# A change to a kernel

A Trainium2 kernel in Tile. Each change is traced through the code before it is run; then its result is given, and at the end why.

## The inputs

From the reference program:

~~~python
D_MODEL = 1024
BATCH = 1
SEQ = 512
DEPTH = 1
GRID_W = 64
CTX_LEN = 256
F32 = jnp.float32
NORM_EPS = 1e-6
HG_HEADS = 4
HG_HEAD_DIM = 128
HG_WIDTH = HG_HEADS * HG_HEAD_DIM
HG_CHUNK = 32
HG_EXP_CLIP = 30.0
AT_HEADS = 8
AT_KV_HEADS = 2
AT_HEAD_DIM = 64
AT_GROUP = AT_HEADS // AT_KV_HEADS
AT_Q_BLOCK = 128
ROPE_THETA = 10000.0
HY_WIDTH = 512
HY_EMB_DIM = 33
HY_BANDS = (HY_EMB_DIM - 1) // 2
HY_FILTER_WIDTH = 64
HY_INNER = 2
HY_FAST_DECAY = 0.3
HY_SLOW_DECAY = 1.5
HY_TARGET = 1e-2
D_FF = 2816
SPLIT_SIZES = (HG_WIDTH, HG_WIDTH, HG_WIDTH, HG_WIDTH, HG_WIDTH,
               AT_HEADS * AT_HEAD_DIM, AT_KV_HEADS * AT_HEAD_DIM, AT_KV_HEADS * AT_HEAD_DIM,
               3 * HY_WIDTH, 3 * D_MODEL)
D_IN = sum(SPLIT_SIZES)
SPLIT_POINTS = tuple(sum(SPLIT_SIZES[:i + 1]) for i in range(len(SPLIT_SIZES) - 1))
kernel_name = "hybrid_dit_hgrn2_gqa_hyena_ctxprefix"
~~~

The reference program's inputs, by name, type and shape:

~~~text
x: float32 [1, 512, 1024]
c: float32 [1, 1024]
ctx: float32 [1, 256, 1024]
c_ctx: float32 [1024]
w_ada: float32 [1, 1024, 6144]
b_ada: float32 [1, 6144]
g_pre_mix: float32 [1, 1024]
g_post_mix: float32 [1, 1024]
g_pre_ffn: float32 [1, 1024]
g_post_ffn: float32 [1, 1024]
w_in: float32 [1, 1024, 7936]
hg_lower_bounds: float32 [1, 2, 512]
hg_norm: float32 [1, 128]
q_norm: float32 [1, 64]
k_norm: float32 [1, 64]
hy_conv_w: float32 [1, 3, 1536]
hy_conv_b: float32 [1, 1536]
hy_w1: float32 [1, 33, 64]
hy_b1: float32 [1, 64]
hy_wi: float32 [1, 2, 64, 64]
hy_bi: float32 [1, 2, 64]
hy_freq: float32 [1, 64]
hy_w_last: float32 [1, 64, 1024]
hy_bias: float32 [1, 512]
w_oa: float32 [1, 512, 1024]
w_ob: float32 [1, 512, 1024]
w_oc: float32 [1, 512, 1024]
w_out: float32 [1, 1024, 1024]
w_up: float32 [1, 1024, 5632]
ffn_conv_w: float32 [1, 3, 5632]
ffn_conv_b: float32 [1, 5632]
w_down: float32 [1, 2816, 1024]
~~~

## The kernel

This version passes the check below. Parts that the changes do not touch are left out, as marked.

~~~python
import math
from contextlib import ExitStack
import numpy as np
import concourse.bacc as bacc
import concourse.bass as bass
import concourse.tile as tile
from concourse import mybir
from concourse.bass import AP
from concourse.bass_utils import run_bass_kernel_spmd
F32 = mybir.dt.float32
F32R = mybir.dt.float32r
U8 = mybir.dt.uint8
AF = mybir.ActivationFunctionType
ALU = mybir.AluOpType
PSUM = bass.MemoryType.PSUM
MUL, ADD, SUB = ALU.mult, ALU.add, ALU.subtract
D = 1024
T = 512
TC = 256
NK = T + TC
KT = D // 128
D_FF = 2816
NFF = D_FF // 128
EPS = 1e-6
C_ID, C_ONE, C_KVB, C_Q2, C_OV, C_WK, C_NWK, C_WKS, C_EPS, C_NH, NCONST = (
    0, 128, 384, 512, 516, 518, 520, 522, 524, 525, 557)
V_BADA, V_G, V_LB, V_HGN, V_QN, V_KN, V_HYC, V_HYB, V_FFN, NVEC = (
    0, 48, 80, 88, 89, 90, 91, 139, 143, 319)
HG_LEVEL = 2.8
HG_CHUNK = 1.0
HG_CHAIN = 2.4
ADA_AT = list(range(1, 28)) + list(range(90, 107, 2))
MERGE = "aaA" * 4 + "ccC" * 4 + "b" * 8 + "B" * 4
NET = (1, 3, 5, 7)
NORMED = 1.4
SCALED = 1.4
POW = 2.2
HX = 0.8
HX_AT = 2.2
EARLY = [-4, -1, 1, 2]
RESID = [-4, -3, -2, -1]
AT_EXP = 4.2
AT_PROB = 6.0
AT_SPLIT = 1.6
GATE = {"a": 4864, "b": 5888, "c": 6912}
class Buf:
    def __init__(self, ap, page=None, at=0, n=0):
        self.ap, self.page, self.at, self.n = ap, page, at, n
    def __getitem__(self, key):
        return self.ap[key]
    @property
    def r(self):
        return self.ap.bitcast(F32R)
    def v(self, off, dims, parts=None):
        a = self.ap if parts is None else self.ap[parts]
        return AP(a.tensor, a.offset + off, [list(a.ap[0])] + [list(d) for d in dims])
    def vr(self, off, dims):
        return self.v(off, dims).bitcast(F32R)
class Wide:
    def __init__(self, bufs, size):
        self.bufs, self.size = bufs, size
    def __getitem__(self, key):
        s = key[1]
        return self.bufs[s.start // self.size].r[:, s.start % self.size:(s.stop - 1) % self.size + 1]
class Page:
    def __init__(self, pool, tag, units):
        self.pool, self.tag, self.units = pool, tag, units
        self.kind, self.tile = None, None
        self.used = [False] * units
        self.free_at = [0] * units
class Arena:
    UNIT = 256
    def __init__(self):
        self.pages = []
        self.clock = 1
    def add(self, pool, sizes):
        new = [Page(pool, f"{pool.name}{i}", n // self.UNIT) for i, n in enumerate(sizes)]
        self.pages += new
        return new
    def remove(self, pages):
        for p in pages:
            assert not any(p.used)
            self.pages.remove(p)
    def has(self, cols, n):
        k = cols // self.UNIT
        return sum(p.units == k and not any(p.used) for p in self.pages) >= n
    def alloc(self, cols, kind="f"):
        k = -(-cols // self.UNIT)
        best = None
        for p in self.pages:
# ... lines 91 to 102 left out
        if best is None:
            free = {x: sum(u.used.count(False) for u in self.pages if u.kind == x or not any(u.used)) for x in "fr"}
            raise MemoryError(f"{cols} columns of {kind}; free units {free}")
        _, p, s = best
        if p.tile is None or p.kind != kind:
            p.kind = kind
            p.tile = p.pool.tile([128, p.units * self.UNIT], F32, tag=p.tag, name=p.tag)
        for i in range(s, s + k):
            p.used[i] = True
        a = s * self.UNIT
        return Buf(p.tile[:, a:a + cols], p, s, k)
    def free(self, *bufs):
        for b in bufs:
            if isinstance(b, (list, tuple)):
                self.free(*b)
                continue
            self.clock += 1
            for i in range(b.at, b.at + b.n):
                assert b.page.used[i]
                b.page.used[i] = False
                b.page.free_at[i] = self.clock
class Mixer:
    def __init__(self, nc, tc, sb, pool, resize, ps, const, vec, masks, i, o):
        self.nc, self.tc, self.sb, self.ps = nc, tc, sb, ps
        self.const, self.vec, self.masks = const, vec, masks
        self.i, self.o = i, o
        self.pool, self.resize = pool, resize
        self.dense_bank = 0
        self.dbanks = [0, 1]
        self.comp_bank = 0
        self.ahead, self.slots, self.reserve = 1, [], 0
        self.jobs_done, self.bank_free, self.ada_at = 0, False, ()
        self.rslot = 0
        self.pin, self.last_pe, self.work, self.time = False, None, 0.0, 0.0
    def A(self, cols=512):
        return self.sb.alloc(cols)
    def R(self, cols=512):
        return self.sb.alloc(cols, "r")
    def reserved(self):
        self.reserve -= 1
        return self.A(1024)
    def free(self, *b):
        self.sb.free(*b)
    def bank(self, n=1):
        return self.ps[:, n * 512:(n + 1) * 512]
    def dbank(self):
        self.dense_bank += 1
        return Buf(self.bank(self.dbanks[self.dense_bank % len(self.dbanks)]))
    def cbank(self):
        self.comp_bank += 1
        return Buf(self.bank(self.cbanks[self.comp_bank % len(self.cbanks)]))
    def split(self, h, l, x, scale=None, engine=None):
        e = engine or self.nc.vector
        self.nc.scalar.activation(h, x, AF.Copy, scale=1.0 if scale is None else scale)
        hf = h.bitcast(F32)
        if scale is None:
            e.tensor_tensor(l, x, hf, op=SUB)
        else:
            e.scalar_tensor_tensor(l, x, scale, hf, op0=MUL, op1=SUB)
    def raw(self):
        self.rslot += 1
        return self.w["raw"][self.rslot % len(self.w["raw"])]
# ... lines 165 to 181 left out
    def done(self, w):
        if not self.slots:
            for x in w:
                self.free(x.bufs)
    def on_pe(self, ins, cycles):
        self.work += cycles / 2400.0
        if self.pin:
            if self.last_pe is not None:
                self.tc.add_manual_dep(ins.ins, self.last_pe.name, mybir.DependencyInfo(mybir.DependencyClass.NoSync, mybir.DependencyReason.DATA), reason="order")
            self.last_pe = ins.ins
    def mm(self, out, w, x, start, stop):
        n = int(np.prod(x.shape[1:]))
        self.on_pe(self.nc.tensor.matmul(out, w, x, start=start, stop=stop), max(n, 64) * (1 if x.dtype == F32R else 4))
    def transpose(self, out, x):
        self.on_pe(self.nc.tensor.transpose(out, x, self.cv(C_ID, 128)), 256)
    def passes(self, out, wh, wl, xh, xl, start, stop):
        self.mm(out, wh, xh, start, False)
        self.mm(out, wh, xl, False, False)
        self.mm(out, wl, xh, False, stop)
    def dense_(self, out, w, x, kts, k0=0, start=True, stop=True):
        wh, wl = w
        for k in range(kts):
            s = slice((k0 + k) * 128, (k0 + k + 1) * 128)
            xh, xl = x[k]
            self.passes(out, wh[:, s], wl[:, s], xh, xl, start and k == 0, stop and k == kts - 1)
            yield 0
    def dense(self, *args, **kw):
        for _ in self.dense_(*args, **kw):
            pass
    def weave(self, streams):
        t, state = self.time, [[g, 0.0, None] for g in streams]
        while state:
            for st in state:
                if st[2] is not None and st[2]():
                    st[2], st[1] = None, max(t, st[1])
            run = next((st for st in state if st[2] is None and st[1] <= t), None)
            if run is None:
                free = [st[1] for st in state if st[2] is None]
                assert free, "every stream waits"
                t = min(free)
                continue
            before, self.time = self.work, t
            r = next(run[0], False)
            t += self.work - before
            if r is False:
                state.remove(run)
            elif callable(r):
# ... lines 229 to 231 left out
    def stream(self, jobs):
        jobs, queue = iter(jobs), []
        while True:
            while len(queue) <= self.ahead:
                job = next(jobs, None)
# ... lines 237 to 248 left out
    def cv(self, c0, n=1, p=128):
        return self.const[:p, c0:c0 + n]
    def vv(self, c0, n=1, p=128):
        return self.vec[:p, c0:c0 + n]
    def sin(self, out, arg, tmp, p):
# ... lines 254 to 258 left out
        v.tensor_scalar(tmp, arg, 1 / (2 * math.pi), magic, op0=MUL, op1=ADD)
        v.tensor_scalar(tmp, tmp, magic, None, op0=SUB)
        for c in (c1, c2, c3):
            v.scalar_tensor_tensor(arg, tmp, -c, arg, op0=MUL, op1=ADD)
        lim = 3.1415925
        v.tensor_scalar(arg, arg, lim, -lim, op0=ALU.min, op1=ALU.max)
        self.nc.scalar.activation(out, arg, AF.Sin)
    def load_tables(self, src):
        t = [self.R(1024) for _ in range(4)]
        for k in range(4):
            self.nc.gpsimd.dma_start(t[k].r, src[:, k * 1024:(k + 1) * 1024])
        return t
    def table(self, t, kind, blk, c0, n):
        o = kind % 2 * 512 + blk * 256 + c0
        return t[kind // 2].r[:, o:o + n], t[2 + kind // 2].r[:, o:o + n]
    def filter_net(self):
        nc, i = self.nc, self.i
        sm, z = self.A(512), self.A(512)
        nc.sync.dma_start(sm[:64, :196], i["hy_small"])
        nc.sync.dma_start(z[:33, :], i["zT"])
        h = None
        arg, tmp = self.A(512), self.A(512)
        for l in range(3):
            yield 9.0
            ps = self.cbank()
            src = z[:33, :] if l == 0 else h[:64, :]
            wt = sm[:33, :64] if l == 0 else sm[:64, 64 * l:64 * l + 64]
            self.mm(ps[:64, :], wt, src, True, True)
            nc.vector.tensor_scalar(arg[:64, :], ps[:64, :], sm[:64, 192 + l:193 + l], sm[:64, 195:196], op0=ADD, op1=MUL)
            h2 = self.A(512)
            self.sin(h2[:64, :], arg[:64, :], tmp[:64, :], 64)
            if h is not None:
                self.free(h)
            h = h2
        self.free(sm, z, arg, tmp)
        self.fh = h
    def filters(self):
        nc, i = self.nc, self.i
        h = self.fh
        wl = self.A(1024)
        nc.scalar.dma_start(wl[:64, :], i["hy_w_last"])
        decay = [self.A(512) for _ in range(4)]
        for k in range(4):
            nc.scalar.dma_start(decay[k][:], i["decay"][:, k * 512:(k + 1) * 512])
        self.fwd = self.load_tables(i["fwd"])
        ws = self.A(1024)
        nc.vector.tensor_tensor(ws[:64, :512], wl[:64, :512], wl[:64, 512:], op=ADD)
        nc.vector.tensor_tensor(ws[:64, 512:], wl[:64, :512], wl[:64, 512:], op=SUB)
        self.free(wl)
        K = self.K = {n: [self.A(512) for _ in range(2)] for n in ("cp", "cm", "sp", "sm")}
        self.Krow = self.A(1024)
        yield 8.0
        def taps(half):
            hs = []
            for par in range(2):
                for mc in range(2):
                    ps = self.cbank()
                    st = h.v(2 * 128 * mc + par, [(2, 128)], slice(0, 64))
                    self.mm(ps[:], st, ws[:64, 512 * half:512 * half + 512], True, True)
                    ch = par * 2 + mc
                    x, hh, ll = self.A(512), self.R(512), self.R(512)
                    nc.vector.tensor_tensor(x[:], ps[:], decay[ch][:], op=MUL)
                    self.split(hh.r, ll.r, x[:])
                    hs.append((hh, ll))
                    self.free(x)
                    yield 0.5
            return hs
        for half in range(2):
            hs = yield from taps(half)
            yield 2.0
            wc = C_WK if half == 0 else C_WKS
            for kc in range(2):
                pe, po = self.cbank(), self.cbank()
                for par, ps in ((0, pe), (1, po)):
                    self.dft(ps[:], [(hh.r, ll.r) for hh, ll in hs], 2 * half + par, par, kc)
                e = self.A(512)
                nc.scalar.activation(e[:], pe[:], AF.Copy, scale=self.cv(wc + kc))
                a, b = ("cp", "cm") if half == 0 else ("sp", "sm")
                for ch in range(2):
                    cs, ks = slice(ch * 256, ch * 256 + 256), slice(kc * 256, kc * 256 + 256)
                    nc.vector.scalar_tensor_tensor(K[a][ch][:, ks], po[:, cs], self.cv(wc + kc), e[:, cs], op0=MUL, op1=ADD)
                    if half == 0:
                        nc.vector.scalar_tensor_tensor(K[b][ch][:, ks], po[:, cs], self.cv(C_NWK + kc), e[:, cs], op0=MUL, op1=ADD)
                    else:
                        nc.vector.scalar_tensor_tensor(K[b][ch][:, ks], po[:, cs], self.cv(wc + kc), e[:, cs], op0=MUL, op1=SUB)
                if half == 1:
                    if kc == 0:
                        nc.scalar.activation(self.Krow[0:1, 512:], po[0:1, :], AF.Copy, scale=2.0 / 1024)
                self.free(e)
                yield 0.6
            if half == 0:
                ps = self.cbank()
                for mc in range(2):
                    th, _ = self.table(self.fwd, 2, mc, 0, 1)
                    hh, ll = hs[mc]
                    self.mm(ps[0:1, :], th, hh.r, mc == 0, False)
                    self.mm(ps[0:1, :], th, ll.r, False, mc == 1)
                nc.scalar.activation(self.Krow[0:1, :512], ps[0:1, :], AF.Copy, scale=2.0 / 1024)
            for p in hs:
                self.free(p)
        self.free(h, ws, decay)
    def dft(self, out, src, kind, par, kc):
        for mc in range(2):
            th, tl = self.table(self.fwd, kind, mc, kc * 128, 128)
            xh, xl = src[par * 2 + mc]
            self.passes(out, th, tl, xh, xl, mc == 0, mc == 1)
    def ada(self, out, w, row, junk):
        self.nc.vector.scalar_tensor_tensor(junk, w, 1.0, row, op0=MUL, op1=MUL, accum_out=out)
    def norm(self, xt, n):
        nc, v = self.nc, self.nc.vector
        accs = [self.A(n) for _ in range(2)]
        for k in range(KT):
            acc, e = accs[k % 2], (nc.gpsimd, v)[k % 2]
            if k < 2:
                nc.scalar.activation(acc[:], xt[k], AF.Square)
            else:
                sq = self.A(n)
                nc.scalar.activation(sq[:], xt[k], AF.Square)
                e.tensor_tensor(acc[:], acc[:], sq[:], op=ADD)
                self.free(sq)
        rb = self.rstd(accs, C_ONE, 1.0 / D, n)
        rs = self.A(n)
        nc.scalar.activation(rs[:], rb[:, :n], AF.Copy)
        for k in range(KT):
            nc.gpsimd.tensor_tensor(xt[k], xt[k], rs[:], op=MUL)
        self.free(accs, rs)
    def mods_of(self, m, ft, w, row, junk=None):
        v = self.nc.vector
        for part in range(2):
            c = 8 * part + ft
            self.ada(m[:, c:c + 1], w[part], row, w[part] if junk is None else junk)
            v.tensor_tensor(m[:, c:c + 1], m[:, c:c + 1], self.vv(V_BADA + c), op=ADD)
        v.scalar_tensor_tensor(m[:, 16 + ft:17 + ft], m[:, 8 + ft:9 + ft], 1.0, self.vv(V_G + ft), op0=ADD, op1=MUL)
    def modulated(self, m, ft, x, hl, name):
        nc = self.nc
        self.last_mod = nc.scalar.activation(x, x, AF.Identity, bias=m[:, ft:ft + 1], scale=m[:, 16 + ft:17 + ft]).ins
        self.split(*hl, x)
    def begin(self):
        nc, i, v = self.nc, self.i, self.nc.vector
        self.cbanks = [6, 7]
        self.slots = [[self.R(1024) for _ in range(2)] for _ in range(2)]
        xb, cb = [self.A(512) for _ in range(8)], [self.A(512) for _ in range(4)]
        xt = [b[:] for b in xb]
        ct = [b[:, k * 256:(k + 1) * 256] for b in cb for k in range(2)]
        nc.scalar.dma_start(self.const, i["const"])
        row = junk = self.A(1024)
        nc.scalar.dma_start(row[0:1, :], i["cond"][0:1, :])
        for k, b in enumerate(xb):
            nc.sync.dma_start(b[:], i["xT"][:, k * 512:(k + 1) * 512])
        rows = [self.A(1024) for _ in range(2)]
        self.row = rows[0]
        wada, groups = [], [Buf(self.bank(g)) for g in range(6)]
        def load_ada(ft):
            wada.append([self.A(1024) for _ in range(2)])
            for part in range(2):
                nc.sync.dma_start(wada[ft][part][:], i["w_ada"][part, :, ft])
# ... lines 415 to 427 left out
        for k in range(2):
            ps = self.bank(k)
            nc.tensor.matmul(ps, self.cv(C_ONE, 128, 1), row[0:1, k * 512:(k + 1) * 512], start=True, stop=True)
            with self.tc.issue_after(last):
                nc.scalar.activation(rows[0][:, k * 512:(k + 1) * 512], ps, AF.Silu)
        m, mc = self.A(24), self.A(24)
        rs = self.rstd([sqs[0]], C_ONE, 1.0 / D, engine=v)
        self.free(sqs)
        self.cbanks.remove(6 + self.comp_bank % 2)
        net = self.filter_net()
        for ft in range(KT):
            if ft:
                load_ada(ft)
            if ft in NET:
                next(net, None)
            wh, wl = self.weights(i["w_first"][ft], (6, 128), nc.gpsimd)
            self.mods_of(m, ft, [b[:] for b in wada[ft]], rows[0][:], junk[:])
            v.tensor_tensor(xt[ft], xt[ft], rs[:], op=MUL)
            self.modulated(m, ft, xt[ft], self.hx[ft], "hx")
            for g in range(6):
                s = slice(g * 128, (g + 1) * 128)
                self.passes(groups[g][:], wh[:, s], wl[:, s], *self.hx[ft], ft == 0, ft == KT - 1)
            self.done((wh, wl))
        for k, b in enumerate(cb):
            nc.sync.dma_start(b[:], i["cT"][:, k * 512:(k + 1) * 512])
        nc.sync.dma_start(rows[1][:], i["cond"][1:2, :].to_broadcast([128, D]))
        nc.scalar.activation(rows[1][:], rows[1][:], AF.Silu)
        self.H = [{} for _ in range(4)]
        for h in range(3):
# ... lines 457 to 464 left out
        for ft in range(KT):
            for _ in range(8):
                next(hy, None)
            self.mods_of(mc, ft, [b[:] for b in wada[ft]], rows[1][:])
            self.modulated(mc, ft, ct[ft], self.hc[ft], "hc")
        for _ in hy:
            pass
        self.free(cb, m, mc, wada, rows[1], self.slots)
        self.slots = []
        self.cbanks = [2, 3, 4, 5, 6, 7]
    def ada_rest(self):
        nc, i, v = self.nc, self.i, self.nc.vector
        for part in range(4):
            raw = [self.A(1024) for _ in range(2)]
            for j in range(KT + 1):
                if j < KT:
                    nc.sync.dma_start(raw[j % 2][:], i["w_ada"][2 + part, :, j])
                if j > 0:
                    b, c = raw[(j - 1) % 2], part * 8 + j - 1
                    self.ada(self.mods[:, c:c + 1], b[:], self.row[:], b[:])
                if j == KT:
                    p = self.mods[:, part * 8:part * 8 + 8]
                    v.tensor_tensor(p, p, self.vv(V_BADA + 16 + 8 * part, 8), op=ADD)
                    self.free(raw)
                yield
    def lower_bounds(self):
        v, nc = self.nc.vector, self.nc
        lb = self.lb = self.A(64)
        raw = self.vv(V_LB, 8)
        v.tensor_tensor(lb[:, 0:8], raw, raw, op=SUB)
        nc.scalar.activation(lb[:, 0:8], lb[:, 0:8], AF.Exp)
        v.reciprocal(lb[:, 8:16], lb[:, 0:8])
        v.tensor_tensor(lb[:, 8:16], lb[:, 8:16], lb[:, 0:8], op=MUL)
        v.tensor_tensor(lb[:, 16:24], lb[:, 8:16], lb[:, 8:16], op=SUB)
        v.tensor_scalar(lb[:, 24:32], lb[:, 16:24], -1.0, 1.0, op0=MUL, op1=ADD)
    def hg_gate(self, ps, n, col, f, k):
        nc, v = self.nc, self.nc.vector
        s, t = self.A(n), self.A(n)
        s_, t_ = s[:, :n], t[:, :n]
        lo, om = self.lb[:, 16 + col:17 + col], self.lb[:, 24 + col:25 + col]
        nc.scalar.activation(s_, ps, AF.Sigmoid)
        nc.scalar.activation(t_, ps, AF.Sigmoid, scale=-1.0)
        v.scalar_tensor_tensor(f, s_, math.exp(30.0), t_, op0=MUL, op1=ALU.min)
        v.scalar_tensor_tensor(f, f, lo, s_, op0=MUL, op1=ADD)
        nc.gpsimd.tensor_scalar(k, t_, om, 1.0, op0=MUL, op1=MUL)
        self.free(s, t)
    def group(self, col):
        return self.i["w_in"][col // 128]
    def hg_jobs(self, h):
        nc, shape = self.nc, (8, 128)
        x, c = self.hx, self.hc
        H = self.H[h]
        def gates(dirn, base):
            def run(w):
                if "kq" not in H:
                    yield lambda: self.mixed >= h - 1
                    H.update(f=self.hgf[h % 2], kq=self.hgkq[h % 2], v=self.A(512), vt=self.A(512),
                             fc=self.A(512), kc=self.A(512), vc=self.A(256), vct=self.A(256))
                ps = self.dbank()
                yield from self.dense_(ps[:], w, x, KT)
                self.hg_gate(ps[:], T, 4 * (1 - dirn) + h, H["f"][:, dirn * 512:dirn * 512 + 512], H["kq"][:, dirn * 1024:dirn * 1024 + 512])
                ps = self.dbank()
                yield from self.dense_(ps[:, :TC], w, c, KT)
                self.hg_gate(ps[:, :TC], TC, 4 * (1 - dirn) + h, H["fc"][:, dirn * 256:dirn * 256 + 256], H["kc"][:, dirn * 256:dirn * 256 + 256])
            return self.group(base + 128 * h), shape, run
        def values(w):
            for n, src, dst in ((T, x, H["vt"]), (TC, c, H["vct"])):
                ps = self.dbank()
                yield from self.dense_(ps[:, :n], w, src, KT)
                nc.scalar.activation(dst[:, :n], ps[:, :n], AF.Copy)
            H["done"] = True
        def other(base, name, fn):
            def run(w):
                ps = self.dbank()
                yield from self.dense_(ps[:], w, x, KT)
                H[name] = fn(ps)
            return self.group(base + 128 * h), shape, run
# ... lines 542 to 547 left out
    def hg_q(self, ps):
        q = self.A(512)
        self.nc.scalar.activation(q[:], ps[:], AF.Copy)
        return q
    def hg_g(self, ps):
        g = self.A(512)
        self.nc.scalar.activation(g[:], ps[:], AF.Sigmoid)
        self.nc.vector.tensor_tensor(g[:], ps[:], g[:], op=MUL)
        return g
    def hg_state(self, H):
# ... lines 558 to 573 left out
        for n, src, dst in ((T, H["vt"], H["v"]), (TC, H["vct"], H["vc"])):
            pt = self.cbank()
            for j in range(n // 128):
                self.transpose(pt[:, j * 128:(j + 1) * 128], src[:, j * 128:(j + 1) * 128])
            nc.scalar.activation(dst[:, :n], pt[:, :n], AF.Copy)
        self.free(H["vt"], H["vct"])
        yield 3.5
# ... lines 581 to 583 left out
        kt = self.A(512)
        nc.scalar.activation(kt[:], pt[:], AF.Copy)
        yield 1.2
        ps = self.cbank()
        for d in range(2):
            for j in range(2):
                self.mm(ps[:, d * 128:(d + 1) * 128], kt[:, (2 * d + j) * 128:(2 * d + j + 1) * 128],
                        H["vc"][:, j * 128:(j + 1) * 128], j == 0, j == 1)
        s0 = self.A(256)
        nc.scalar.activation(s0[:], ps[:, :256], AF.Copy)
        self.free(kr, kt, H["fc"], H["kc"], H["vc"])
        return s0
    def hg_states(self):
        for h, H in enumerate(self.H):
            yield lambda: "done" in H
            yield 1.0
            H["s0"] = yield from self.hg_state(H)
    def hg_mixes(self):
        for h, H in enumerate(self.H):
            yield lambda: "done" in H
            yield 1.0
            yield from self.hg_mix(H)
            self.mixed = h + 1
    def hg_outputs(self):
        v = self.nc.vector
        for h, H in enumerate(self.H):
            yield lambda: "o" in H
            yield 1.0
            sq, t1 = H["o"]
            rb = yield from self.rstd_([sq], C_OV)
            v.tensor_tensor(t1[:], t1[:], rb[:], op=MUL)
            ah, al = self.R(512), self.R(512)
            self.split(ah.r, al.r, t1[:])
            self.abc["a"].append((ah, al))
            self.free(t1, sq)
    def hg_mix(self, H):
        nc, v = self.nc, self.nc.vector
        mm = self.mm
        kq, q, f2 = H["kq"], H["q"], H["f"]
        kd = self.A(512)
# ... lines 624 to 629 left out
        ps = self.cbank()
        for c in range(4):
            s = slice(c * 128, (c + 1) * 128)
            mm(ps[:, s], kd[:, s], q[:, s], True, True)
        nc.scalar.activation(sc[:], ps[:], AF.Copy)
        self.free(kd)
        tb, toff, tw = f2, 0, 512
        for lev in range(7):
# ... lines 638 to 640 left out
            v.tensor_copy(qm.v(0, [(2 * b, n2), (b, 2), (1, b)]), kq.v(512, [(2 * b, n2), (1024 + b, 2), (1, b)]))
            nc.scalar.activation(km.v(0, [(2 * b, n2), (b, 2), (1, b)]), kq.v(1024, [(2 * b, n2), (b - 1024, 2), (1, b)]), AF.Copy)
            a = kq.v(1024, [(512 + b, 2), (2 * b, n2), (1, b)])
            v.tensor_tensor(a, a, tb.v(toff + tw + 1, [(-1, 2), (2, n2), (0, b)]), op=MUL)
# ... lines 645 to 652 left out
            for c in range(4):
                s = slice(c * 128, (c + 1) * 128)
                mm(ps[:, s], km[:, s], qm[:, s], True, True)
            v.copy_predicated(diag, self.masks[:, lev].unsqueeze(1).to_broadcast([128, 4, 128]), ps.v(0, [(128, 4), (1, 128)]))
            self.free(km, qm)
# ... lines 658 to 660 left out
        for d, cs in order:
            pt = self.cbank()
            for c in cs:
                self.transpose(pt[:, c * 128:(c + 1) * 128], kq[:, d * 1024 + c * 128:d * 1024 + (c + 1) * 128])
            s = slice(128, 512) if d == 0 else slice(0, 384)
            nc.scalar.activation(kt[d][:, s], pt[:, s], AF.Copy)
        yield 1.4
        yield lambda: "s0" in H
        us = []
        for d, cs in order:
            pu = self.cbank()
            for c in cs:
                s = slice(c * 128, (c + 1) * 128)
                mm(pu[:, s], kt[d][:, s], H["v"][:, s], True, True)
            us.append(pu)
        self.free(kt)
        s0 = H["s0"]
        st = [self.A(512) for _ in range(2)]
        state = [{}, {}]
        for d, cs in order:
            state[d][cs[0]] = s0[:, d * 128:(d + 1) * 128]
        for k in range(3):
            for d, cs in order:
                c = cs[k]
                to = c + 2 * d - 1
                state[d][to] = st[d][:, to * 128:(to + 1) * 128]
                v.scalar_tensor_tensor(state[d][to], state[d][c], tb[:, toff + d * tw + c:toff + d * tw + c + 1], us[d][:, c * 128:(c + 1) * 128], op0=MUL, op1=ADD)
        yield HG_CHAIN
        ps = self.cbank()
        for c in range(4):
            s = slice(c * 128, (c + 1) * 128)
            mm(ps[:, s], H["v"][:, s], sc[:, s], True, False)
            mm(ps[:, s], state[1][c], kq[:, 1536 + c * 128:1536 + (c + 1) * 128], False, False)
            mm(ps[:, s], state[0][c], kq[:, 512 + c * 128:512 + (c + 1) * 128], False, True)
        self.free(st, sc)
        sq, t1 = self.A(512), self.A(512)
        nc.scalar.activation(sq[:], ps[:], AF.Square)
# ... lines 698 to 700 left out
    def rstd(self, *args, **kw):
        g = self.rstd_(*args, **kw)
        while True:
            try:
                next(g)
            except StopIteration as e:
                return e.value
    def rstd_(self, sqs, ones_col, scale=1.0, n=T, engine=None):
        nc, v = self.nc, self.nc.vector
        nc_ = n // 128
        ps = self.cbank()
        for j, sq in enumerate(sqs):
            for c in range(nc_):
                self.mm(ps[:, 2 * c:2 * c + 2], sq[:, c * 128:(c + 1) * 128], self.cv(ones_col, 2), j == 0 and c == 0, j == len(sqs) - 1 and c == nc_ - 1)
        ms = self.A(16)
        v.tensor_scalar(ms[:, 0:nc_], ps.v(0, [(2, nc_)]), scale, EPS, op0=MUL, op1=ADD)
# ... lines 717 to 726 left out
    def conv3(self, out, ps, w):
        nc, v = self.nc, self.nc.vector
        nc.scalar.activation(out, ps, AF.Identity, bias=w[:, 3:4], scale=w[:, 1:2])
        v.scalar_tensor_tensor(out[:, 1:T], ps[:, 0:T - 1], w[:, 0:1], out[:, 1:T], op0=MUL, op1=ADD)
        v.scalar_tensor_tensor(out[:, 0:T - 1], ps[:, 1:T], w[:, 2:3], out[:, 0:T - 1], op0=MUL, op1=ADD)
# ... lines 732 to 734 left out
            def run(w):
                ps = self.dbank()
                yield from self.dense_(ps[:], w, self.hx, KT)
                t = z[part] = self.A(512)
                self.conv3(t[:], ps[:], self.vv(V_HYC + 4 * (4 * part + ct), 4))
                if part == 1:
                    self.nc.vector.tensor_tensor(z[2][:], z[2][:], t[:], op=MUL)
                    self.free(t)
                    self.us[ct] = z[2]
                elif part == 0:
                    self.x0s[ct] = t
# ... lines 746 to 751 left out
        for par in range(2):
# ... lines 753 to 824 left out
        self.free([k[ch] for k in K.values()])
# ... lines 826 to 849 left out
    def hyena(self):
# ... lines 851 to 854 left out
        Y = []
# ... lines 856 to 867 left out
        def context(w, n):
            if n == 0:
                self.kvc = self.A(2 * TC)
            ps = self.dbank()
            yield from self.dense_(ps[:, :TC], w, self.hc, KT)
            nc.scalar.activation(self.kvc[:, n * TC:(n + 1) * TC], ps[:, :TC], AF.Copy)
        def keys(w):
            ps = self.dbank()
            yield from self.dense_(ps[:], w, self.hx, KT)
            self.kin = [self.key_in(T, ps[:]), self.key_in(TC, self.kvc[:, 0:TC])]
        def values(w):
            ps = self.dbank()
            yield from self.dense_(ps[:], w, self.hx, KT)
            self.vt = self.A(T)
            nc.scalar.activation(self.vt[:], ps[:], AF.Copy)
        def queries(w):
            ps = self.dbank()
            yield from self.dense_(ps[:], w, self.hx, KT)
            x, s = self.A(T), self.A(T)
            nc.scalar.activation(x[:], ps[:], AF.Copy, scale=self.vv(V_QN))
            nc.scalar.activation(s[:], ps[:], AF.Square)
            self.xs.append((x, s))
# ... lines 890 to 896 left out
    def turn(self, x, t):
        nc, v = self.nc, self.nc.vector
        for blk in range(4):
            o = blk ^ 1
            nc.scalar.activation(t[32 * blk:32 * blk + 32, :], x[32 * o:32 * o + 32, :], AF.Copy)
        v.tensor_tensor(x, x, self.rope[0][:], op=MUL)
        v.tensor_tensor(t, t, self.rope[1][:], op=MUL)
        v.tensor_tensor(x, x, t, op=ADD)
    def key_in(self, n, src):
        kg, sq = self.A(n), self.A(n)
        self.nc.scalar.activation(kg[:], src, AF.Copy, scale=self.vv(V_KN))
        self.nc.scalar.activation(sq[:], src, AF.Square)
        return kg, sq
    def at_key_norm(self, n, kg, sq):
        nc, v = self.nc, self.nc.vector
        rs = self.A(n)
        ps = self.cbank()
        self.mm(ps[:, :n], self.cv(C_KVB, 128), sq[:], True, True)
        nc.scalar.activation(rs[:], ps[:, :n], AF.Sqrt, bias=self.cv(C_EPS))
        v.reciprocal(rs[:], rs[:])
        v.tensor_tensor(kg[:], kg[:], rs[:], op=MUL)
        self.free(sq, rs)
# ... lines 919 to 934 left out
    def at_value_part(self, n, src):
        nc = self.nc
        ps = self.cbank()
        for j in range(n // 128):
            self.transpose(ps[:, j * 128:(j + 1) * 128], src[:, j * 128:(j + 1) * 128])
        out = self.R(2 * n)
        dims, x = [(128, n // 64), (1, 64)], ps.v(0, [(64, n // 64), (1, 64)])
        h = out.vr(0, dims)
        nc.scalar.activation(h, x, AF.Copy)
        nc.vector.tensor_tensor(out.vr(64, dims), x, h.bitcast(F32), op=SUB)
        return [out.r[:, j * 256:(j + 1) * 256] for j in range(n // 128)], out
    def at_prepare(self):
# ... lines 947 to 958 left out
        for g in range(4):
# ... lines 960 to 963 left out
            for c in range(4):
                self.mm(ps[:, 2 * c:2 * c + 2], s[:, c * 128:(c + 1) * 128], self.cv(C_Q2, 2), True, True)
            r = rq.v(2 * g, [(8, 4), (1, 2)])
            v.tensor_scalar(r, ps.v(0, [(2, 4), (1, 2)]), EPS, 64.0, op0=ADD, op1=MUL)
# ... lines 968 to 978 left out
        for x, _ in self.xs:
            s = self.A(T)
            self.turn(x[:], s[:])
            for e, (here, other) in enumerate(((slice(0, 64), slice(64, 128)), (slice(64, 128), slice(0, 64)))):
                dst = self.R(T)
                self.qs.append(dst)
                nc.scalar.activation(dst.r[here], x[here, :], AF.Copy)
                v.tensor_tensor(dst.r[other], x[here, :], dst[here, :], op=SUB)
            self.free(x, s)
            yield 4.0
        self.free(self.rope)
    def scores(self, h, half):
# ... lines 991 to 993 left out
        ss = [self.ps[:, 1024 + e * NK:1024 + (e + 1) * NK] for e in range(2)]
        for part, m, at in ((1, TC, (T, 0)), (0, T, (0, TC))):
            for e in range(2):
                qc = q.r[:, (2 * half + e) * 128:(2 * half + e + 1) * 128]
                for hl in range(2):
                    self.mm(ss[e][:, at[e]:at[e] + m], qc, self.ks[part][kv][hl].r, hl == 0, hl == 1)
        for e in range(2):
            c, s = 2 * half + e, ss[e]
            st, p = self.A(4), self.A(NK)
            r = self.rq[:, c * 8 + h:c * 8 + h + 1]
            v.reduce_max(st[:, 0:1], s, axis=mybir.AxisListType.X)
            v.tensor_scalar(st[:, 1:2], st[:, 0:1], r, -1.0, op0=MUL, op1=MUL)
            nc.scalar.activation(p[:], s, AF.Exp, bias=st[:, 1:2], scale=r, accum_out=st[:, 2:3])
            v.reciprocal(st[:, 3:4], st[:, 2:3])
            gp.tensor_scalar(p[:], p[:], st[:, 3:4], 1.0, op0=MUL, op1=MUL)
            self.free(st)
            pr.append(p)
        return pr
    def all_scores(self):
        yield lambda: len(self.qs) == 8 and len(self.abc["c"]) == 4
        yield 2.0
        self.dbanks, self.pr, jobs = [1, 5], {}, self.jobs_done
        yield lambda: self.jobs_done > jobs
        self.bank_free = True
        for n in range(16):
            if n > 1:
                yield lambda: self.attended >= n - 2
            self.pr[n] = self.scores(n // 2, n % 2), self.time + AT_PROB
            yield AT_EXP
    def attention(self):
# ... lines 1024 to 1027 left out
        def values():
            n, g, kv, out, ph, pl = todo.pop(0)
            h, half = n // 2, n % 2
            for j in range(2):
                st = self.vhl[2 * g + j][:, kv * 128:(kv + 1) * 128]
                for x in (ph, pl):
                    self.mm(out, st, x.r[:, j * 256:(j + 1) * 256], g == 0 and j == 0 and x is ph, g == 2 and j == 1 and x is pl)
            self.free(ph, pl)
            if half and g == 2:
                if h % 2 == 0:
                    self.bt, self.btmp = self.A(T), self.A(T)
                bt, tmp = self.bt, self.btmp
                lo, hi = slice(0, 64), slice(64, 128)
                here, other = (lo, hi) if h % 2 == 0 else (hi, lo)
                nc.scalar.activation(tmp[here, :], pv[other, :], AF.Copy)
                v.tensor_tensor(bt[here, :], pv[here, :], tmp[here, :], op=ADD)
                if h % 2:
# ... lines 1045 to 1075 left out
        def gate(w, j):
            ps = self.dbank()
            yield from self.dense_(ps[:], w, self.hx, KT)
            gates[j] = self.A(512)
            nc.scalar.activation(gates[j][:], ps[:], AF.Tanh, scale=0.5)
# ... lines 1081 to 1107 left out
    HALF = (slice(0, 256), slice(256, 512))
    def project_out(self, name, kts, src, x, cut, use):
        nc = self.nc
        st = self.out[name] = {"y": [], "sq": ({}, {})}
        ws = {}
        def evacuate(ps, j, halves):
            if len(st["y"]) == j // 2:
                st["y"].append(self.reserved())
            y = st["y"][j // 2][:, j % 2 * 512:j % 2 * 512 + 512]
            for half in halves:
                cs = self.HALF[half]
                sq = st["sq"][half][j] = self.A(256)
                nc.scalar.activation(sq[:], ps[:, cs], AF.Square)
            cs = self.HALF[halves[0]] if len(halves) == 1 else slice(0, 512)
            nc.scalar.activation(y[:, cs], ps[:, cs], AF.Copy, scale=self.gg[name][:, j:j + 1])
        def tile(j, halves, part):
            def run(w):
                k0 = 8 * part
                n = min(8, kts - k0)
                if w:
                    if (j, part) == (0, 0):
                        use()
                    ws[j, part] = w
                if part == 0:
                    self.ops = self.dbank()
                cs = slice(0, 512) if len(halves) == 2 else self.HALF[halves[0]]
                xs = [(h[:, cs], l[:, cs]) for h, l in x()[k0:k0 + n]]
                yield from self.dense_(self.ops[:, cs], ws[j, part], xs, n, start=k0 == 0, stop=k0 + n == kts)
                if halves == (1,):
                    self.done(ws[j, part])
                if k0 + n == kts:
                    evacuate(self.ops, j, halves)
            return run
# ... lines 1141 to 1149 left out
    def normed(self, name, half, sink):
        nc, v, gp = self.nc, self.nc.vector, self.nc.gpsimd
        yield lambda: name in self.out
        st = self.out[name]
        ps = Buf(self.bank(4 + half))
        acc = None
        for j in range(KT):
            if j == KT - 1:
                yield 1.2
                self.sums(ps, [acc], True, False)
            yield lambda: j in st["sq"][half]
            sq = st["sq"][half][j]
            if j == 0:
                acc = sq
# ... lines 1164 to 1166 left out
        yield 0.6
        self.sums(ps, [sq], False, True)
        rb = yield from self.scales(ps, ps)
        rs = self.A(256)
        nc.scalar.activation(rs[:], rb[:, 0:256], AF.Copy)
        self.scaled += 1
        for p in (3, 0, 1, 2):
            e, y, r = gp if p == 3 else v, self.pair(st["y"][p], half), self.pair(self.xr[p], half)
            e.tensor_tensor(y, y, rs.v(0, [(0, 2), (1, 256)]), op=MUL)
            e.tensor_tensor(r, r, y, op=ADD)
# ... lines 1177 to 1182 left out
    def pair(self, b, half):
        return b.v(256 * half, [(512, 2), (1, 256)])
    def sums(self, ps, sqs, first, last):
        for k, sq in enumerate(sqs):
            for c in range(2):
                self.mm(ps[:, 2 * c:2 * c + 2], sq[:, c * 128:(c + 1) * 128], self.cv(C_ONE, 2),
                        first and k == 0 and c == 0, last and k == len(sqs) - 1 and c == 1)
            self.free(sq)
    def scales(self, ps, rb):
        v = self.nc.vector
        ms, dg = self.A(16), self.A(256)
        v.tensor_scalar(ms[:, 0:2], ps.v(0, [(2, 2)]), 1.0 / D, EPS, op0=MUL, op1=ADD)
        self.nc.gpsimd.tensor_tensor(ms[:, 4:6], ms[:, 0:2], self.cv(C_NH, 2), op=ALU.pow)
        for c in range(2):
            v.tensor_scalar(dg[:, c * 128:(c + 1) * 128], self.cv(C_ID, 128), ms[:, 4 + c:5 + c], 1.0, op0=MUL, op1=MUL)
        yield POW
        self.mm(rb[:, 0:256], self.cv(C_ONE, 128), dg[:], True, True)
        self.free(ms, dg)
        yield SCALED
        return rb
    def second(self, half):
# ... lines 1204 to 1206 left out
        ps = Buf(self.bank(6 + half))
        def sink(p, r):
            sq = self.A(512)
            nc.scalar.activation(sq.v(0, [(256, 2), (1, 256)]), r, AF.Square)
            v.tensor_tensor(sq[:, :256], sq[:, :256], sq[:, 256:], op=ADD)
            sqs.append(sq)
            if p > 0:
                self.sums(ps, sqs[-2:-1], p == 1, False)
        yield from self.normed("mix", half, sink)
        yield 0.8
        self.sums(ps, sqs[-1:], False, True)
        rb = yield from self.scales(ps, ps)
        for p in range(4):
            y = self.out["mix"]["y"][p]
            v.tensor_tensor(self.pair(y, half), self.pair(self.xr[p], half), rb.v(0, [(0, 2), (1, 256)]), op=MUL)
            for j in (2 * p, 2 * p + 1):
                t = y[:, j % 2 * 512:j % 2 * 512 + 512][:, cs]
                nc.scalar.activation(t, t, AF.Identity, bias=self.mods[:, 8 + j:9 + j], scale=self.a2[:, j:j + 1])
                h, l = self.hx[j]
                self.split(h[:, cs], l[:, cs], t)
# ... lines 1227 to 1231 left out
    def last(self, half):
        out = Buf(self.o["out"])
        def sink(p, r):
            self.nc.sync.dma_start(out.v(1024 * p + 256 * half, [(512, 2), (1, 256)]), r)
        yield from self.normed("ffn", half, sink)
    def up_jobs(self, first):
        nc, v = self.nc, self.nc.vector
        self.act, z = [], []
        def early(g):
            self.early.append(self.weights(self.i["w_up"][g], (8, 128), None, self.held))
# ... lines 1242 to 1250 left out
                h, l = self.R(512), self.R(512)
                self.split(h.r, l.r, a[:])
                self.act.append((h, l))
                self.free(a, b)
        def both(half, gs):
            def run(_):
                order = sorted(gs, key=lambda g: (g - self.dense_bank - 1) % 4)
                if gs[0] == half == 0:
                    self.free(*self.mh)
                if gs[0] == 4:
                    yield lambda: self.scaled == 2
                for k in range(KT):
                    if gs[0] == half == 0 and k in (2, 5):
                        early(len(self.early))
                    yield lambda: len(self.normed_at[half]) > k
                    yield max(0, self.normed_at[half][k] - self.time)
                    h, l = (x[:, self.HALF[half]] for x in self.hx[k])
                    s = slice(k * 128, (k + 1) * 128)
                    for g in order:
                        wh, wl = self.early[g]
                        self.passes(self.bank(g)[:, self.HALF[half]], wh[:, s], wl[:, s], h, l, k == 0, k == KT - 1)
                        yield 0
                if half == 1:
                    for g in gs:
                        convolved(self.bank(g), g)
                    if gs[-1] == first - 1:
                        self.free(self.held)
                        self.dbanks = [0, 1, 2, 3]
            return None, None, run
        def whole(g):
            def run(w):
                ps = self.dbank()
                yield from self.dense_(ps[:], w, self.hx, KT)
                convolved(ps, g)
            return self.i["w_up"][g], (8, 128), run
        yield both(0, [0, 1, 2, 3])
        for g in range(4, first, 2):
            yield both(0, [g, g + 1])
        for g in range(0, first, 2):
            yield both(1, [g, g + 1])
        for g in range(first, 2 * NFF):
            yield whole(g)
    def run(self):
        nc, v, i = self.nc, self.nc.vector, self.i
        own = lambda n, cols: Buf(self.pool.tile([128, cols], F32, tag=n, name=n)[:])
        self.w = {n: [own(f"w_{n}{k}", 1024) for k in range(c)] for n, c in (("raw", 3),)}
        hxb = [[own(f"hx_{n}{k}", 512) for n in "hl"] for k in range(KT)]
        self.mods = own("mods", 48)
        self.hx = [(h.r, l.r) for h, l in hxb]
        self.begin()
        self.hgkq = [self.A(2048) for _ in range(2)]
        self.hgf = [self.A(1024) for _ in range(2)]
        self.hgtot = self.A(1024)
        mt = self.A(896)
        nc.scalar.dma_start(mt[:], i["masks"])
        v.tensor_copy(self.masks[:].rearrange("p a b -> p (a b)"), mt[:])
        self.free(mt)
        with self.tc.issue_after(self.last_mod):
            self.lower_bounds()
        self.abc = {"a": [], "b": [], "c": []}
        self.jobs_done = 0
        self.rest, self.ada_at, self.m = self.ada_rest(), ADA_AT, []
        self.mixed, self.transformed, self.attended, self.qs = 0, False, 0, []
        P = [list(self.hg_jobs(h)) for h in range(4)]
        hy = self.hy_jobs(3)[:2]
        x0 = [self.hy_jobs(c)[2] for c in range(4)]
        at = list(self.at_jobs())
        jobs = P[0] + P[1] + P[3][3:] + hy + P[2] + at[:2] + P[3][:3] + at[2:] + x0
        merge = dict(zip("aAcCbB", self.merge_jobs("a", True, False) + self.merge_jobs("c", False, False) + self.merge_jobs("b", False, True)))
        jobs += [merge[n].pop(0) for n in MERGE]
        self.scaled = 0
        self.out, self.normed_at, self.early, self.held = {}, ([], []), [], []
        def before_out():
            self.dbanks, self.cbanks = [0, 1, 2, 3], [6, 7]
            self.a2 = self.A(8)
            self.gg = {"mix": self.A(8), "ffn": self.A(8)}
            v.tensor_tensor(self.gg["mix"][:], self.mods[:, 0:8], self.vv(V_G + 8, 8), op=MUL)
            v.scalar_tensor_tensor(self.a2[:], self.mods[:, 16:24], 1.0, self.vv(V_G + 16, 8), op0=ADD, op1=MUL)
        def before_down():
            for _ in self.rest:
                pass
            v.tensor_tensor(self.gg["ffn"][:], self.mods[:, 24:32], self.vv(V_G + 24, 8), op=MUL)
        out = list(self.project_out("mix", KT, i["w_out"], lambda: [(h.r, l.r) for h, l in self.mh], 2, before_out))
        jobs += out
        def also(job, g, k):
            def run(w):
                if k is not None:
                    self.xr.append(self.reserved())
                    nc.sync.dma_start(self.xr[k][:], i["xT"][:, k * 1024:(k + 1) * 1024])
                if g is not None:
                    self.early.append(self.weights(i["w_up"][g], (8, 128), None, self.held))
                yield from job[2](w)
            return job[:2] + (run,) + job[3:]
        self.xr = []
        for n in sorted(set(EARLY + RESID)):
            at = n - len(out)
            jobs[at] = also(jobs[at], EARLY.index(n) if n in EARLY else None, RESID.index(n) if n in RESID else None)
        jobs += list(self.up_jobs(6))
        jobs += list(self.project_out("ffn", NFF, i["w_down"], lambda: [(h.r, l.r) for h, l in self.act], 7, before_down))
        self.pin = True
        self.weave([self.hg_mixes(), self.hg_states(), self.hg_outputs(), self.hyena(), self.at_prepare(), self.all_scores(), self.attention(),
                    self.second(0), self.second(1), self.last(0), self.last(1), self.stream(jobs)])
PAGES = [1024] * 17 + [512] * 33
WIDE = [2048] * 3
SPLIT = [512] * 12
def build(tc, i, o):
    nc = tc.nc
    with tc.tile_pool(name="page", bufs=1) as sb, tc.tile_pool(name="ps", bufs=1, space=PSUM) as ps, ExitStack() as stack:
        banks = ps.tile([128, 4096], F32, name="banks")
        const = sb.tile([128, NCONST], F32, name="const")
        vec = sb.tile([128, NVEC], F32, name="vec")
        masks = sb.tile([128, 7, 128], U8, name="masks")
        arena = Arena()
        arena.add(sb, PAGES)
        wide = stack.enter_context(tc.tile_pool(name="wide", bufs=1))
        pages = arena.add(wide, WIDE)
        def resize():
            arena.remove(pages)
            stack.pop_all().close()
            arena.add(stack.enter_context(tc.tile_pool(name="thin", bufs=1)), SPLIT)
        m = Mixer(nc, tc, arena, sb, resize, banks, const, vec, masks, i, o)
        m.run()
def short(a):
    a = np.asarray(a, np.float64)
    m, e = np.frexp(a)
    h = np.ldexp(np.round(m * 4096) / 4096, e)
    return h.astype(np.float32), (a - h).astype(np.float32)
def constants():
# ... lines 1379 to 1401 left out
    for fn in (np.cos, np.sin):
        for par in range(2):
            t = fn(ang[par])
            if fn is np.sin:
                t[0] = alt
            tabs.append(t)
    def pack(ts):
        full = np.stack([t.reshape(2, 128, 256).transpose(1, 0, 2) for t in ts], 1)
        h, l = short(full)
        return np.ascontiguousarray(np.concatenate([h.reshape(128, -1), l.reshape(128, -1)], 1))
# ... lines 1412 to 1420 left out
    dec = np.exp((-t * deltas).astype(np.float64)).astype(f32)
    order = np.concatenate([2 * (mc * 128 + p) + par for par in range(2) for mc in range(2)])
    decay = dec[order].reshape(4, 128, 512).transpose(1, 0, 2).reshape(128, 2048)
    row = (np.arange(T) // 64).astype(f32)
    col = (np.arange(T) % 64).astype(f32)
# ... lines 1426 to 1428 left out
    rope = np.concatenate([np.tile(co, (4, 1)), np.concatenate([-si, si, -si, si])], 1).astype(f32)
    return {"const": c, "masks": masks, "fwd": fwd, "inv": inv, "zT": z.T, "decay": decay, "rope": rope}
def groups(w, cols):
    k, n = w.shape
    return w.reshape(k // 128, 128, n // cols, cols).transpose(2, 1, 0, 3)
def layout(x, c, ctx, c_ctx, w_ada, b_ada, g_pre_mix, g_post_mix, g_pre_ffn, g_post_ffn,
           w_in, hg_lower_bounds, hg_norm, q_norm, k_norm, hy_conv_w, hy_conv_b, hy_w1, hy_b1,
# ... lines 1436 to 1439 left out
    def tokens(y):
        return y.reshape(-1, KT, 128).transpose(2, 1, 0).reshape(128, -1)
# ... lines 1442 to 1449 left out
    for at, g in ((V_QN, q_norm[0]), (V_KN, k_norm[0])):
        vec[:, at] = np.tile(np.concatenate([g[0::2], g[1::2]]), 2)
# ... lines 1452 to 1456 left out
    a["vec"] = vec
    cols = np.arange(w_in.shape[2])
    cols[2560:3200] = 2560 + np.arange(640).reshape(10, 32, 2).transpose(0, 2, 1).reshape(-1)
    a["w_in"] = g = groups(w_in[0][:, cols], 128)
    a["w_first"] = np.stack([g[k + h] for h in range(3) for k in (0, 16)], 2).transpose(1, 0, 2, 3)
    for n, w in (("a", w_oa), ("b", w_ob), ("c", w_oc)):
# ... lines 1463 to 1477 left out
def kernel(**inputs):
    a = layout(**{n: np.asarray(v) for n, v in inputs.items()})
    nc = bacc.Bacc("TRN2", target_bir_lowering=False, num_devices=1)
    arrays = {f"in_{n}": v for n, v in a.items()}
    args = {n: nc.dram_tensor(f"in_{n}", v.shape, mybir.dt.from_np(v.dtype), kind="ExternalInput").ap() for n, v in a.items()}
    out = nc.dram_tensor("out", (128, KT * T), F32, kind="ExternalOutput").ap()
    with tile.TileContext(nc) as tc:
        build(tc, args, {"out": out})
    r = run_bass_kernel_spmd(nc, [arrays], core_ids=[0]).results[0]["out"]
    return np.ascontiguousarray(r.reshape(128, KT, T).transpose(2, 1, 0).reshape(1, T, D))
~~~

## The check

Each version is built for the chip and then run in the instruction-level simulator with its race detector on. The run must end, and the outputs must be finite and agree with the reference within bounds. A version can fail by a data race, a semaphore race, a deadlock, NaN or inf, wrong values, a read of memory that it has not written, or a refusal by the build. The simulator fills memory that was never written with NaN and refuses most reads of bytes that still belong to an earlier tile. Tile gives a tile its slot at its first write; tiles of one tag take their slots in the order in which the code first writes them, while other ready work may be reordered; a deadlock over slots is found when the kernel is built.

## Change 1, to the kernel above

~~~diff
--- before.py
+++ after.py
@@ -303,6 +303,15 @@
         self.fwd = self.load_tables(i["fwd"])
         ws = self.A(1024)
         nc.vector.tensor_tensor(ws[:64, :512], wl[:64, :512], wl[:64, 512:], op=ADD)
+        st, wh, wlo = self.R(512), self.R(1024), self.R(1024)
+        lo, hi = slice(0, 64), slice(64, 128)
+        nc.scalar.activation(st.r[lo], h[lo, :], AF.Copy)
+        nc.vector.tensor_tensor(st.r[hi], h[lo, :], st[lo, :], op=SUB)
+        for rows in (lo, hi):
+            nc.scalar.activation(wh.r[rows], ws[lo, :], AF.Copy)
+        for rows in (lo, hi):
+            nc.vector.tensor_tensor(wlo.r[rows], ws[lo, :], wh[lo, :], op=SUB)
+        self.free(h, ws)
         nc.vector.tensor_tensor(ws[:64, 512:], wl[:64, :512], wl[:64, 512:], op=SUB)
         self.free(wl)
         K = self.K = {n: [self.A(512) for _ in range(2)] for n in ("cp", "cm", "sp", "sm")}
@@ -313,8 +322,10 @@
             for par in range(2):
                 for mc in range(2):
                     ps = self.cbank()
-                    st = h.v(2 * 128 * mc + par, [(2, 128)], slice(0, 64))
-                    self.mm(ps[:], st, ws[:64, 512 * half:512 * half + 512], True, True)
+                    cols, ws_ = [(2, 128)], slice(512 * half, 512 * half + 512)
+                    at = 2 * 128 * mc + par
+                    self.mm(ps[:], st.vr(at, cols), wh.r[:, ws_], True, False)
+                    self.mm(ps[:], st.vr(at, cols), wlo.r[:, ws_], False, True)
                     ch = par * 2 + mc
                     x, hh, ll = self.A(512), self.R(512), self.R(512)
                     nc.vector.tensor_tensor(x[:], ps[:], decay[ch][:], op=MUL)
@@ -356,7 +367,7 @@
                 nc.scalar.activation(self.Krow[0:1, :512], ps[0:1, :], AF.Copy, scale=2.0 / 1024)
             for p in hs:
                 self.free(p)
-        self.free(h, ws, decay)
+        self.free(st, wh, wlo, decay)
     def dft(self, out, src, kind, par, kc):
         for mc in range(2):
             th, tl = self.table(self.fwd, kind, mc, kc * 128, 128)
@@ -1293,9 +1304,9 @@
     def run(self):
         nc, v, i = self.nc, self.nc.vector, self.i
         own = lambda n, cols: Buf(self.pool.tile([128, cols], F32, tag=n, name=n)[:])
+        self.mods = own("mods", 48)
         self.w = {n: [own(f"w_{n}{k}", 1024) for k in range(c)] for n, c in (("raw", 3),)}
         hxb = [[own(f"hx_{n}{k}", 512) for n in "hl"] for k in range(KT)]
-        self.mods = own("mods", 48)
         self.hx = [(h.r, l.r) for h, l in hxb]
         self.begin()
         self.hgkq = [self.A(2048) for _ in range(2)]
~~~

### Trace

1. The hunks, in order.
 - `filters`, first hunk: adds `st` (512, kind r), `wh` and `wlo` (1024 each, kind r). It adds three ScalarE copies and three VectorE subtractions, then `self.free(h, ws)`. All of this sits between the write of `ws[:64, :512]` and the write of `ws[:64, 512:]`.
 - `taps`: one fp32 matmul over 64 rows becomes two F32R matmuls over 128 rows into the same `cbank()`.
 - end of `filters`: the free list becomes `st, wh, wlo, decay`.
 - `run`: `self.mods = own("mods", 48)` moves two lines up.

2. The move of `mods`. `own` only calls `self.pool.tile(...)` under its own tag. The first uses of `self.mods` are in `ada_rest`, after `begin`. `self.hx` and `self.w` still exist before `self.begin()`. Nothing reads `mods` between the old and new places, and the size stays at 48 columns, so this hunk is neutral.

3. The operands of the stacked stationary tile. `st.r[lo]` is h rounded to F32R on partitions 0-63. `st.r[hi]` is `h[lo, :]` minus `st[lo, :]` on partitions 64-127. Both SBUF inputs of that subtraction start at partition 0, so no pair starts in different quadrants, and the output alone moves to 64. The passing kernel's `dst.r[other]` line in `at_prepare` has the same form. `h` comes from `h2[:64, :]`, written by the `Sin` activation over all 512 columns. Every byte of `st` is therefore written before use.

4. The algebra. Rows 0-63 of `wh` and rows 64-127 of `wh` hold the same rounded weights, since both loops read `ws[lo, :]`. `wlo` likewise holds the remainder twice. The first matmul gives (h_hi + h_lo)·w_hi and the second gives (h_hi + h_lo)·w_lo. Their sum is h·w, so the arithmetic is sound if `ws` is complete.

5. Indices in `taps`. `at = 256*mc + par`: first trip 0, middle trip 256 (par 0, mc 1), last trip 257. With step 2 and count 128 the last column is 257 + 254 = 511, inside 512. `ws_` is 0:512 for half 0 and 512:1024 for half 1, inside 1024. The output is 512 fp32, one bank.

6. PSUM flags. The first matmul has start True and stop False, the second start False and stop True, on the same `ps`. No other matmul is issued between them into that bank by this generator, as no yield lies between them. The Trainium skill's PSUM page says the first matmul clears the bank's written bits and later ones without the flag add where the bit is set. Accumulation is correct.

7. Who writes `ws` before the new reads? The code order is now:
 `nc.vector.tensor_tensor(ws[:64, :512], wl[:64, :512], wl[:64, 512:], op=ADD)`
 then `nc.scalar.activation(wh.r[rows], ws[lo, :], AF.Copy)` for both `rows`,
 then `nc.vector.tensor_tensor(wlo.r[rows], ws[lo, :], wh[lo, :], op=SUB)`,
 then `self.free(h, ws)`,
 and only then `nc.vector.tensor_tensor(ws[:64, 512:], wl[:64, :512], wl[:64, 512:], op=SUB)`.
 `ws[lo, :]` spans all 1024 columns. Columns 512-1023 have no writer in this function before the copies. Dependencies are tracked in the order the code issues the accesses, so the later write becomes a write after read and waits for the copies. No schedule makes the difference of the weights reach `wh`.

8. Who uses those columns? For half 1, `taps(1)` takes `wh.r[:, 512:1024]` and `wlo.r[:, 512:1024]`. Nothing rewrites them after the early copies. The results feed `K["sp"]`, `K["sm"]` and `Krow[0:1, 512:]`, the sine half of the filter spectrum. The hyena branch of the output uses `K`. The late write into `ws` is read by nobody.

9. What do the unwritten columns contain? `alloc` hands out a slice of a page. Its printed lines make a new tile only under `if p.tile is None or p.kind != kind`; otherwise the page's live tile is reused and its old bytes remain. The choice of page stands in omitted lines. `begin` allocates many kind f buffers of 1024: two per `load_ada`, eight feature tiles, sixteen in all, plus `row` and `rows`. `w_ada` DMAs fill whole 1024-column buffers on 128 partitions. If `ws` lands in such a page still of kind f, the read finds finite leftovers inside the same tile and no check on ownership objects. If the page changed from kind r, or was fresh, the bytes belong to an earlier tile or hold NaN, and the read itself would be refused.

10. Which is likelier? The arena keeps `kind` and `free_at` per page and its error text counts empty pages of either kind as usable. Keeping a tile over reuse of the same kind is the purpose of the `p.kind != kind` test, and plenty of kind f pages of that size have been filled by the end of `begin`. The position of `filters` in the run is in omitted lines of `hyena` or `begin`. Finite leftovers are the likelier content, though the printed lines do not settle it.

11. The write to `ws` after its free. No `alloc` comes between `self.free(h, ws)` and the late write. `K` is allocated after it. If `K` reuses the page with kind f it is the same tile, and overlap is tracked; if the kind changes, the new tile waits for the old one's accessors, the late write included. No race arises.

12. Freeing `h` early. The last reads of `h` are the copy and subtraction into `st`, both issued before the free, and `taps` no longer names `h`. The closure reads `st`, which is not rebound later in `filters`. This is clean.

13. Space. Held through the filter taps: before, h 512 + ws 1024; now 512 + 1024 + 1024, a growth of 1024 columns. The total cannot be formed because page choice and concurrent streams are in omitted lines. A refusal is possible but not shown.

14. Weighing. The certain fault is that the sine-half weights are taken before they exist, on every schedule. Its form depends on the page: old finite data in the same tile gives a wrong `sp`/`sm` spectrum and wrong output; a new tile gives a refused read. The forecast is wrong values, with the refused read as the main alternative.

Verdict before the run: it gives wrong values (chance of passing: 2 in 100).

### Result

The version read memory that it had not written, or went out of bounds.

~~~text
RuntimeError: Attempt to read data for sbuf tensor page14_2508 (id: 117) accessed memory that's potentially conflicting with
  - page14_850 (line 109, 
~~~

## Trying a fix

Steps 7 and 9 found this fault. The message takes their refused-read branch: tensor `page14_2508` is a 1024-column page, likely that of `ws`, and its unwritten half conflicts with the earlier `page14_850`. Line 109 belongs to that earlier tile; the message is cut there.

~~~diff
--- before.py
+++ after.py
@@ -304,4 +304,5 @@
         ws = self.A(1024)
         nc.vector.tensor_tensor(ws[:64, :512], wl[:64, :512], wl[:64, 512:], op=ADD)
+        nc.vector.tensor_tensor(ws[:64, 512:], wl[:64, :512], wl[:64, 512:], op=SUB)
         st, wh, wlo = self.R(512), self.R(1024), self.R(1024)
         lo, hi = slice(0, 64), slice(64, 128)
@@ -313,5 +314,4 @@
             nc.vector.tensor_tensor(wlo.r[rows], ws[lo, :], wh[lo, :], op=SUB)
         self.free(h, ws)
-        nc.vector.tensor_tensor(ws[:64, 512:], wl[:64, :512], wl[:64, 512:], op=SUB)
         self.free(wl)
         K = self.K = {n: [self.A(512) for _ in range(2)] for n in ("cp", "cm", "sp", "sm")}
~~~

Both halves of `ws` are now written before the copies and subtractions read them, so the sine half reaches `wh` and `wlo`. The order of allocations and frees is unchanged, so the space total is that of the version that already built. What remains is a fault hidden behind the first: the rounding of the two-pass product, or a page dependency in another stream. Both look unlikely. Chance of passing: 90 in 100.

The patched version passed the check.

The run confirms that writing both halves of `ws` before its readers cures the fault; it was not run on a chip. Nothing of the change is given up, and the added order is the true dependency. Moving the new block below the old `SUB` line would serve as well. The message does not name `ws`, but the patch moves only the write of its second half and the refusal goes, so the refused read was one of `ws`. No run tested the move of `mods` or the two-pass product alone.

## Why change 1 failed

The deciding rule is the check's own: the simulator refuses most reads of bytes that still belong to an earlier tile, this one included. Before the change, `taps` was the reader of `ws`, and both halves were written by then. A chip would be harmed too, though that is not run: leftover bytes would enter `wh.r[:, 512:1024]`, and nothing rewrites them.

The trace in hindsight. Steps 7 and 8 found the fault. Step 10 then chose its form on a guess: "Finite leftovers are the likelier content". It leaned on the kind f buffers of `begin` that step 9 had counted and took it that `ws` would land in one of their live tiles.

The printed `p.kind != kind` test makes a new tile at a change of kind, and kind r buffers of 1024 columns exist too: the four of `self.slots`, which `begin` frees at its end. The four of `load_tables` are still held when `ws` is allocated, so they take other pages out of its choice. The printed lines do not show which buffer was in `page14_850`, nor whether `filters` allocates `ws` before or after `begin` frees the slots, so the slots are only an example of how a page can come to change its kind. Step 9 had already said that a page turned from kind r would be refused. A read with no writer under its own name should have led the ranking in step 14.

Step 13 gave the lasting growth, 1024 columns. Until `self.free(h, ws)` the old and new buffers coexist, so the extra there is 2560 columns. The patched version has the same overlap and builds.

To carry over. When an edit inserts a read of a whole buffer between two partial writes of it, list the writer of every column before that read. In an arena that makes new tiles on a change of kind, most reads of unwritten columns are refused where the page has a new tile, and take old data where the page's live tile is reused and an earlier buffer in that tile has written all the bytes read. It is a fault in both cases, so do not count on either form.
